# A change to a kernel

A Trainium2 kernel in Tile. Each change is traced through the code before it is run; then its result is given, and at the end why.

## The inputs

From the reference program:

~~~python
D_MODEL = 1024
BATCH = 1
SEQ = 512
DEPTH = 1
GRID_W = 64
CTX_LEN = 256
N_Q_HEADS = 8
N_KV_HEADS = 2
HEAD_DIM = 64
GROUP = N_Q_HEADS // N_KV_HEADS
ATTN_DIM = N_Q_HEADS * HEAD_DIM
KV_DIM = N_KV_HEADS * HEAD_DIM
CONV_DIM = D_MODEL - ATTN_DIM
MIX_DIM = ATTN_DIM + CONV_DIM
CONV_K = 3
OFF_K = ATTN_DIM
OFF_V = OFF_K + KV_DIM
OFF_B = OFF_V + KV_DIM
OFF_C = OFF_B + CONV_DIM
OFF_U = OFF_C + CONV_DIM
MIX_IN_DIM = OFF_U + CONV_DIM
D_FF = 2816
N_MOD = 9
ROPE_THETA = 10000.0
Q_BLOCK = 128
ATTN_SCALE = HEAD_DIM ** -0.5
EPS = 1e-6
CHUNK = 64
N_META = 16
DN_HEADS = 8
DN_DK = 128
DN_DV = 256
DN_CONV = 4
DN_QK = DN_HEADS * DN_DK
DN_V = DN_HEADS * DN_DV
SB_HEADS = 8
SB_DH = 128
SB_W = SB_HEADS * SB_DH
SB_BLOCK = 128
D_FF_2 = -(-8 * D_MODEL // (3 * 256)) * 256
PROJ_WIDTH = 2 * DN_QK + 2 * DN_V + 2 * DN_HEADS + 3 * SB_W + 2 * D_MODEL
RMS_EPS = 1e-6
L2_EPS = 1e-6
_drawn_inputs = setup_inputs
def setup_inputs(seed=0):
    out = dict(first_inputs(seed))
    for name, value in second_inputs(seed + 1).items():
        if name != "x":
            out[name + "_2"] = value
    return out
def setup_inputs(seed=0):
    import zlib
    import numpy as np
    out = dict(_drawn_inputs(seed))
    spreads = {}
    factors = {'norm_ffn1': 5.793,
     'q_norm': 8.0,
     'k_norm': 8.0,
     'attn_out_norm': 4.316,
     'conv_out_norm': 4.358,
     'norm_ffn2': 6.478,
     'norm_mix_gain_2': 4.062,
     'dn_out_norm_gain_2': 8.0,
     'sb_q_norm_gain_2': 27.492,
     'sb_k_norm_gain_2': 26.957,
     'norm_ffn_gain_2': 12.953}
    for name, (base, spread) in spreads.items():
        noise = np.random.default_rng([zlib.crc32(name.encode()), seed]).standard_normal(out[name].shape)
        drawn = base * np.exp(spread * noise) if base else spread * noise
        out[name] = __import__('jax').numpy.asarray(drawn.astype(out[name].dtype))
    for name, factor in factors.items():
        out[name] = (out[name] * factor).astype(out[name].dtype)
    return out
~~~

## The kernel

This version passes the check below. Parts that the changes do not touch are left out, as marked.

~~~python
from contextlib import ExitStack
import numpy as np
import concourse.bass as bass
import concourse.tile as tile
from concourse import mybir
F32 = mybir.dt.float32
F32R = mybir.dt.float32r
I32 = mybir.dt.int32
AF = mybir.ActivationFunctionType
ALU = mybir.AluOpType
AX = mybir.AxisListType
PSUM = bass.MemoryType.PSUM
P = 128
D = 1024
KD = 8
S = 512
C = 256
# ... lines 18 to 64 left out
    return np.ascontiguousarray(w.reshape(k // P, P, n // P, P).transpose(2, 1, 0, 3))
def prepare(inp):
    a = {k: np.asarray(v) for k, v in inp.items()}
    f = lambda v: v.reshape(-1, P).T
    cols = []
    for n, w in VEC:
        v = a[n]
        if n in ("q_norm", "k_norm"):
            v = np.concatenate([v[0], v[0]])[:, None]
        elif n in ("conv_w", "conv_q_2", "conv_k_2", "conv_v_2"):
            v = np.concatenate([f(v[0, j]) for j in range(v.shape[1])], axis=1)
        elif n in ("dn_a_log_2", "dn_dt_bias_2"):
            v = np.broadcast_to(v[0][None, :], (P, w))
        else:
            v = f(v)
        assert v.shape == (P, w), (n, v.shape)
        cols.append(v)
    eye, base, rope = consts()
    win = a["w_in_2"][0]
    d = {
        "xt": np.ascontiguousarray(a["x"][0].T.reshape(KD, P, S)),
        "ctxt": np.ascontiguousarray(a["ctx"][0].T.reshape(KD, P, C)),
        "metat": np.ascontiguousarray(a["meta_tokens_2"].T.reshape(KD, P, NM).transpose(1, 0, 2)),
        "vec": np.ascontiguousarray(np.concatenate(cols, axis=1)),
        "cst": base, "rope": rope, "eye": eye,
        "wada": np.ascontiguousarray(a["w_ada"][0]),
        "w1i": pack(a["w_ffn1_in"][0]), "w1o": pack(a["w_ffn1_out"][0]),
        "wmi": pack(a["w_mix_in"][0]), "wmo": pack(a["w_mix_out"][0]),
        "w2i": pack(a["w_ffn2_in"][0]), "w2o": pack(a["w_ffn2_out"][0]),
        "win": pack(np.concatenate([win[:, :6144], win[:, 6160:]], axis=1)),
        "wab": np.ascontiguousarray(win[:, 6144:6160].reshape(KD, P, 16).transpose(1, 0, 2)),
        "wbd": np.ascontiguousarray(a["w_branch_dn_2"][0].reshape(16, P, D)),
        "wbs": pack(a["w_branch_sb_2"][0]), "wo": pack(a["w_out_2"][0]),
        "w3i": pack(a["w_ffn_in_2"][0]), "w3o": pack(a["w_ffn_out_2"][0]),
    }
    return d
INS = ["xt", "ctxt", "metat", "vec", "cst", "rope", "eye", "wada", "w1i", "w1o", "wmi", "wmo", "w2i", "w2o",
       "win", "wab", "wbd", "wbs", "wo", "w3i", "w3o"]
class K:
    def __init__(self, tc, d, dbg=None):
        self.tc = tc
        self.nc = tc.nc
        self.d = d
        self.dbg = dbg or {}
        self.V, self.A, self.T = tc.nc.vector, tc.nc.scalar, tc.nc.tensor
    def dump(self, name, i, ap):
        if name in self.dbg:
            self.nc.sync.dma_start(self.dbg[name][i], ap)
    def vec(self, name, i=0, n=1):
        o, w = VOFF[name]
        return self.vect[:, o + i:o + i + n]
    def cs(self, name, n=P):
        o = CST.index(name) * P
        return self.cst[:, o:o + n]
    def csr(self, name):
        o = {"sl": 0, "ti": P}[name]
        return self.cstr[:, o:o + P]
    def tt(self, out, a, b, op):
        return self.V.tensor_tensor(out=out, in0=a, in1=b, op=op)
    def stt(self, out, a, s, b, op0, op1):
        return self.V.scalar_tensor_tensor(out=out, in0=a, scalar=s, in1=b, op0=op0, op1=op1)
    def ts(self, out, a, s1, op0, s2=None, op1=None):
        if op1 is None:
            return self.V.tensor_scalar(out=out, in0=a, scalar1=s1, scalar2=None, op0=op0)
        return self.V.tensor_scalar(out=out, in0=a, scalar1=s1, scalar2=s2, op0=op0, op1=op1)
    def act(self, out, a, func, bias=0.0, scale=1.0, **kw):
        return self.A.activation(out=out, in_=a, func=func, bias=bias, scale=scale, **kw)
    def split(self, h, l, src):
        self.act(h, src, AF.Copy)
        self.tt(l, src, h.bitcast(F32), ALU.subtract)
    def wload(self, ap, n, pre=None):
        raw = self.perm.tile([P, 1024], F32, name="raw", tag="raw", bufs=3)
        if pre is not None:
            pre(raw)
        else:
            dst = raw[:, :n]
            if len(ap.shape) == 3 and ap.shape[1] * ap.shape[2] == n:
                dst = dst.rearrange("p (a b) -> p a b", b=ap.shape[2])
            self.last_load = self.nc.sync.dma_start(dst, ap)
        wh = self.perm.tile([P, 1024], F32R, name="wh", tag="wh", bufs=self.NW)
# ... lines 145 to 155 stand in the diff
            jobs[i][1](loaded.pop(i))
            if bg:
                bg(i)
    def mm3(self, out, w, y, start, stop):
        outs = out if isinstance(out, list) else [out]
        ys = y if isinstance(y, list) else [y]
        for i, (a, b) in enumerate(((0, 0), (0, 1), (1, 0))):
            for o, yy in zip(outs, ys):
                self.T.matmul(o, lhsT=w[a], rhs=yy[b], start=start and i == 0, stop=stop and i == 2)
    def gemm(self, outs, ws, nk, ys, k0=0, start=True, stop=True):
        for k in range(nk):
            wh, wl = ws[k // 8]
            c = (k % 8) * P
            self.mm3(outs, (wh[:, c:c + P], wl[:, c:c + P]), ys(k0 + k), start and k == 0, stop and k == nk - 1)
    def open_mm(self, bufs=2):
        self.es_mm.close()
        self.mmb = bufs
        self.pmm = self.es_mm.enter_context(self.tc.tile_pool(name="pmm", bufs=1, space=PSUM))
    def mmtile(self):
        return self.pmm.tile([P, 1024], F32, name="mm", tag="mm", bufs=self.mmb)
    def rsqrt(self, out, v, a):
        self.act(a, v, AF.Ln)
        self.act(out, a, AF.Exp, scale=-0.5)
        self.act(a, out, AF.Square)
        self.stt(v, v, -0.5, a, ALU.mult, ALU.mult)
        self.stt(out, v, 1.5, out, ALU.add, ALU.mult)
    def rsqrt_small(self, out, v, a, b):
        self.ts(a.bitcast(I32), v.bitcast(I32), 1, ALU.logical_shift_right)
        self.ts(out.bitcast(I32), a.bitcast(I32), -1.0, ALU.mult, float(0x5F3759DF), ALU.add)
        for _ in range(3):
            self.tt(a, out, out, ALU.mult)
            self.stt(b, v, -0.5, a, ALU.mult, ALU.mult)
            self.stt(out, b, 1.5, out, ALU.add, ALU.mult)
    def pin(self, after):
        with self.tc.issue_after(after.ins):
            return self.A.preload_act_table_set(NEXP)
    def sq_add(self, f, src, lo, hi, pool, scale=1.0):
        if f == 0:
            self.act(self.acc[:, lo:hi], src, AF.Square, scale=scale)
        else:
            q = pool.tile([P, hi - lo], F32, name="sq", tag=f"sq{hi - lo}", bufs=2)
            self.act(q, src, AF.Square, scale=scale)
            self.tt(self.acc[:, lo:hi], self.acc[:, lo:hi], q, ALU.add)
    def r_from_acc(self, r, spans, pool, bank, n=D):
        v = pool.tile([P, 770], F32, name="rv", tag="tg", bufs=1 if pool.name == "m1" else 2)
        a = pool.tile([P, 770], F32, name="ra", tag="tu", bufs=2)
        for i, (ca, cr, k) in enumerate(spans):
            ps = bank()
            self.T.matmul(ps[:, :k], lhsT=self.cs("ones"), rhs=self.acc[:, ca:ca + k], start=True, stop=True)
            self.ts(v[:, cr:cr + k], ps[:, :k], 1.0 / n, ALU.mult, EPS, ALU.add)
            o = slice(cr, cr + k)
            self.rsqrt(r[:, o], v[:, o], a[:, o])
    def make_y(self, k, src, gain, dh, dl):
        self.act(dh, src, AF.Copy, scale=gain)
        self.stt(dl, src, gain, dh.bitcast(F32), ALU.mult, ALU.subtract)
    def ffn(self, kind, w_in, w_out, groups, pool, fin, bg=None, late=None):
        A_, n = kind == "A", (768 if kind == "A" else 512)
        r = self.r
        hid = {}
        gu = {}
        def ys(k):
            y, z = self.yh[k], self.yl[k]
            if kind == "A":
                return [(y[:, :512], z[:, :512]), (self.ych[k], self.ycl[k])]
            if kind == "B":
                return [(y[:, :256], z[:, :256]), (y[:, 256:514], z[:, 256:514])]
            return [(y[:, :512], z[:, :512])]
        def outs(ps):
            return {"A": [ps[:, :512], ps[:, 512:770]], "B": [ps[:, :256], ps[:, 512:770]], "C": [ps[:, :512]]}[kind]
        def scaled(ps, nm):
            t = pool.tile([P, 770], F32, name=nm, tag=nm, bufs=2)
            if kind == "A":
                self.tt(t, ps[:, :770], r, ALU.mult)
            elif kind == "B":
                v = lambda q: q.rearrange("p (a b) -> p a b", a=2)
                self.tt(v(t[:, :512]), v(ps)[:, :, :256], v(r[:, :512]), ALU.mult)
                self.V.tensor_copy(t[:, 512:514], ps[:, 768:770])
            else:
                self.tt(t[:, :512], ps[:, :512], r[:, :512], ALU.mult)
            return t
        parts = [(0, 0, 512, 512)] + ([(514, 512, 256, 513)] if A_ else [])
        def ys_main(k):
            y, z = self.yh[k], self.yl[k]
            return [(y[:, :512], z[:, :512]), (self.ych[k][:, 2:], self.ycl[k][:, 2:])]
        held = []
        def main(ws):
            ps = self.mmtile()
            self.gemm([ps[:, :512], ps[:, 514:770]], ws, KD, ys_main)
            held.append((ps, ws))
        def product(ws):
            if ws:
                ps = self.mmtile()
# ... lines 248 to 254 stand in the diff
                ps = product(ws)
                t = scaled(ps, "tg")
                for c, o, w, b in parts:
                    self.last_silu = self.act(t[:, c:c + w], t[:, c:c + w], AF.Silu, bias=0.0 if kind == "C" else t[:, b:b + 1])
                gu[f] = t
            return go
        def up(f, slot):
            def go(ws):
                ps = product(ws)
                t = scaled(ps, "tu")
                g = gu.pop(f)
                hh = pool.tile([P, n], F32R, name="hh", tag=f"hh{slot}")
                hl = pool.tile([P, n], F32R, name="hl", tag=f"hl{slot}")
                for c, o, w, b in parts:
                    if kind == "C":
                        self.tt(t[:, c:c + w], t[:, c:c + w], g[:, c:c + w], ALU.mult)
                    else:
                        self.stt(t[:, c:c + w], t[:, c:c + w], t[:, b:b + 1], g[:, c:c + w], ALU.add, ALU.mult)
                    self.split(hh[:, o:o + w], hl[:, o:o + w], t[:, c:c + w])
                hid[f] = (hh, hl)
            return go
        def out(grp, f, last):
            def go(ws):
                ps = self.mmtile()
                pieces = lambda k: [(hid[grp[k]][0][:, o:o + w], hid[grp[k]][1][:, o:o + w]) for _, o, w, _ in parts]
# ... lines 280 to 296 stand in the diff
        self.tt(dst, src, self.vec("b_ada", m * 8, 8), ALU.add)
    def ada_pe(self, m, pool, psum, own):
        ps = []
        def part(k):
            def go(ws):
                if k == 0:
                    ps.extend(psum.tile([P, 512], F32, name="ap", tag="b0", bufs=2) for _ in range(2))
                if own:
                    raw = self.perm.tile([P, 1024], F32, name="raw", tag="raw", bufs=3)
                    self.ada_dma(raw, m, k)
                    hs = []
                    for h in range(2):
                        i = 4 * (k % 2) + h
                        hs.append([pool.tile([P, 768], F32R, name=n, tag=n + str(i))[:, :512] for n in ("hh", "hl")])
                        self.split(*hs[h], raw[:, h * 512:(h + 1) * 512])
                else:
                    hs = [[w[:, h * 512:(h + 1) * 512] for w in ws[0]] for h in range(2)]
                for h in range(2):
                    for i in range(2):
                        self.T.matmul(ps[h][:4], lhsT=self.csr4[:, k, :], rhs=hs[h][i],
                                      start=k == 0 and i == 0, stop=k == KD - 1 and i == 1)
            return go
        def end(ws):
            row = pool.tile([P, 1024], F32, name="row", tag="araw", bufs=2)
            self.act(row[:4, :512], ps[0][:4], AF.Copy)
            self.V.tensor_copy(row[:4, 512:], ps[1][:4])
            tp = psum.tile([P, 512], F32, name="sb", tag="b1", bufs=2)
            t = tp[:, :32].rearrange("p (f c) -> p f c", c=4)
            for f in range(KD):
                self.T.transpose(t[:, f, :], row[:4, f * P:(f + 1) * P], self.cs("ident")[:4, :4])
            for i, dst in enumerate((self.mx, self.mc)):
                self.ada_out(m, dst[:, m, :], t[:, :, i])
                self.tt(dst[:, m, :], dst[:, m, :], t[:, :, 2 + i], ALU.add)
        w = lambda k: [] if own else [(self.d["wada"][k * P:(k + 1) * P, m * D:(m + 1) * D], 1024)]
        return [(w(k), part(k)) for k in range(KD)] + [([], end)]
    def ada_dve(self, m, pool, psum):
        n = 2 if m < 5 else 1
        acc = [pool.tile([P, 1024], F32, name="aacc", tag=f"aacc{i}", bufs=1) for i in range(n)]
        for k in range(KD):
            raw = pool.tile([P, 1024], F32, name="araw", tag="araw", bufs=2)
            self.ada_dma(raw, m, k)
            for i in range(n):
                c = self.csil[:, k, i:i + 1]
                if k == 0:
                    self.ts(acc[i], raw, c, ALU.mult)
                else:
                    self.stt(acc[i], raw, c, acc[i], ALU.mult, ALU.add)
            yield
        for i in range(n):
            dst = (self.mx, self.mc)[i]
            t = pool.tile([P, 1024], F32, name="atr", tag="araw", bufs=2)
            self.V.transpose(t, acc[i])
            rd = pool.tile([P, 32], F32, name="ard", tag="ard", bufs=2)
            self.V.tensor_reduce(out=rd, in_=t.rearrange("p (b j) -> p b j", j=32), axis=AX.X, op=ALU.add)
            ps = psum.tile([P, 512], F32, name="aps", tag="b0", bufs=2)
            self.T.matmul(ps[:, :32], lhsT=self.sel, rhs=rd, start=True, stop=True)
            for q in range(4):
                sl = slice(32 * q, 32 * q + 32)
                self.tt(dst[sl, m, :], ps[sl, :32].rearrange("p (t q) -> p t q", q=4)[:, :, q],
                        self.vec("b_ada", m * 8, 8)[sl], ALU.add)
            yield
    def ffn1(self):
        tc, nc = self.tc, self.nc
        with ExitStack() as es:
            pool = es.enter_context(tc.tile_pool(name="f1", bufs=1, side="left", reuse_waits="tile"))
            psum = es.enter_context(tc.tile_pool(name="pf1", bufs=1, space=PSUM))
            self.ctx = [pool.tile([P, C], F32, name="ctx", tag=f"ctx{k}") for k in range(KD)]
            cs = pool.tile([P, 16], F32, name="cs")
            nc.sync.dma_start(self.vect, self.d["vec"])
            nc.sync.dma_start(self.cst[:, :P], self.d["cst"][:, :P])
            self.csil = pool.tile([P, 8, 2], F32, name="csil")
            cc = self.vec("c", 0, 16)
            self.pre = self.pin(self.act(cs, cc, AF.Silu))
            self.V.tensor_copy(self.csil, cs.rearrange("p (c k) -> p k c", c=2))
            self.csr4 = pool.tile([P, 8, 4], F32R, name="csr4")
            self.split(self.csr4[:, :, :2], self.csr4[:, :, 2:], self.csil)
            self.run(self.ada_pe(1, pool, psum, False), ahead=2)
            with tc.issue_after(self.last_load.ins):
                nc.sync.dma_start(self.cst[:, P:], self.d["cst"][:, P:NPERM])
                for k in range(KD):
                    nc.sync.dma_start(self.x[k], self.d["xt"][k])
                    nc.sync.dma_start(self.ctx[k], self.d["ctxt"][k])
                self.sel = pool.tile([P, P], F32, name="sel")
                nc.sync.dma_start(self.sel, self.d["cst"][:, NPERM + P:])
            ga = pool.tile([P, 2, 8], F32, name="ga")
            self.stt(ga[:, 0], self.mx[:, 1, :], 1.0, self.vec("norm_ffn1", 0, 8), ALU.add, ALU.mult)
            self.stt(ga[:, 1], self.mc[:, 1, :], 1.0, self.vec("norm_ffn1", 0, 8), ALU.add, ALU.mult)
            for k in range(KD):
                self.make_y(k, self.x[k], ga[:, 0, k:k + 1], self.yh[k][:, :512], self.yl[k][:, :512])
                self.make_y(k, self.ctx[k], ga[:, 1, k:k + 1], self.ych[k][:, 2:], self.ycl[k][:, 2:])
            def norms(ws):
                for k in range(KD):
                    self.sq_add(k, self.x[k], 0, 512, pool)
# ... lines 390 to 401 stand in the diff
            def rest():
                for m in range(2, 9):
                    yield from self.ada_dve(m, pool, psum)
                    if m == 2:
                        self.ts(g2[:, 0], self.mx[:, 2, :], 0.5, ALU.mult)
                        self.ts(g2[:, 1], self.mc[:, 2, :], 0.5, ALU.mult)
                    if m == 4:
                        for i, mm in enumerate((self.mx, self.mc)):
# ... lines 410 to 416 stand in the diff
                self.stt(self.ctx[f], ps[:, 512:768], g2[:, 1, f:f + 1], self.ctx[f], ALU.mult, ALU.add)
                if last:
                    self.dump("x1", f, self.x[f])
                    self.dump("c1", f, self.ctx[f])
                    self.make_y(f, self.x[f], g4[:, 0, f:f + 1], self.yh[f][:, :512], self.yl[f][:, :512])
                    self.make_y(f, self.ctx[f], g4[:, 1, f:f + 1], self.ych[f][:, 2:], self.ycl[f][:, 2:])
                    for i, m in ((0, self.mx), (1, self.mc)):
                        self.split(self.ych[f][:, i:i + 1], self.ycl[f][:, i:i + 1], m[:, 3, f:f + 1])
                        self.V.tensor_copy(self.yh[f][:, 512:514], self.ych[f][:, 0:2].bitcast(F32))
                        self.V.tensor_copy(self.yl[f][:, 512:514], self.ycl[f][:, 0:2].bitcast(F32))
                    self.sq_add(f, self.x[f], 0, 512, pool)
                    self.sq_add(f, self.ctx[f], 512, 768, pool)
            self.ffn("A", self.d["w1i"], self.d["w1o"], [list(range(0, 8)), list(range(8, 15)), list(range(15, 22))],
                     pool, fin, bg, late)
            for _ in gen:
                pass
    def mixer1(self, yc):
        tc, nc = self.tc, self.nc
        r = self.r
        W = self.d["wmi"]
        with ExitStack() as es:
            pool = es.enter_context(tc.tile_pool(name="m1", bufs=1, side="left", reuse_waits="tile"))
            es_p = es.enter_context(ExitStack())
            psum = es_p.enter_context(tc.tile_pool(name="pm1", bufs=1, space=PSUM))
            tg = "s"
            rope = pool.tile([P, 2 * S], F32, name="rope")
            nc.sync.dma_start(rope, self.d["rope"])
            cos, sin = rope[:, :S], rope[:, S:]
            blk = pool.tile([P, P], F32, name="blk")
            nc.sync.dma_start(blk, self.d["cst"][:, NPERM:NPERM + P])
            bank = lambda: psum.tile([P, 512], F32, name=tg, tag=tg, bufs=2)
            self.r_from_acc(r, [(0, 0, 512), (512, 514, 256)], pool, bank)
            nc.vector.memset(r[:, 512:514], 1.0)
            ksh = [pool.tile([P, S + C], F32R, name="ksh", tag=f"ksh{g}") for g in range(2)]
            ksl = [pool.tile([P, S + C], F32R, name="ksl", tag=f"ksl{g}") for g in range(2)]
            qs = [pool.tile([P, S], F32R, name="qs", tag=f"qs{h}") for h in range(8)]
            vs = pool.tile([P, 6, 2, P], F32R, name="vs")
            at = [pool.tile([P, S], F32, name="at", tag=f"at{j}") for j in range(4)]
            tv = pool.tile([P, 770], F32, name="tv")
            sct = [cos, sin, tv[:, :S], pool.tile([P, S], F32, name="sct")]
            v2 = lambda q: q.rearrange("p (a b) -> p a b", a=2)
            def ysA(k):
                return [(self.yh[k][:, :512], self.yl[k][:, :512]), (self.ych[k], self.ycl[k])]
            def ysB(k):
                y, z = self.yh[k], self.yl[k]
                return [(y[:, :256], z[:, :256]), (y[:, 256:514], z[:, 256:514])]
            def kv_in(ws):
                ps = self.mmtile()
                self.gemm([ps[:, :512], ps[:, 512:770]], ws, KD, ysA)
                t = pool.tile([P, 770], F32, name="tg", tag="tg", bufs=1)
                self.tt(t, ps[:, :770], r, ALU.mult)
                o = pool.tile([P, 768], F32, name="ko", tag="to", bufs=2)
                self.act(o[:, :512], t[:, :512], AF.Identity, bias=t[:, 512:513])
                self.act(o[:, 512:], t[:, 514:], AF.Identity, bias=t[:, 513:514])
                return o
            def x_in(ws, out):
                ps = self.mmtile()
                self.gemm([ps[:, :256], ps[:, 512:770]], ws, KD, ysB)
                t = pool.tile([P, 770], F32, name="tg", tag="tg", bufs=1)
                self.V.tensor_copy(t[:, 512:513], ps[:, 768:769])
                self.tt(v2(t[:, :512]), v2(ps)[:, :, :256], v2(r[:, :512]), ALU.mult)
                self.act(out, t[:, :512], AF.Identity, bias=t[:, 512:513])
            def head_norm(o, n, gain):
                q = pool.tile([P, 770], F32, name="tu", tag="tu", bufs=2)
                self.act(q[:, :n], o, AF.Square)
                v = tv
                for c in range(0, n, 512):
                    w = min(512, n - c)
                    ps = bank()
                    self.T.matmul(ps[:, :w], lhsT=blk, rhs=q[:, c:c + w], start=True, stop=True)
                    self.ts(v[:, c:c + w], ps[:, :w], 1.0 / 64, ALU.mult, EPS, ALU.add)
                a = pool.tile([P, 770], F32, name="tu", tag="tu", bufs=2)
                self.rsqrt(q[:, :n], v[:, :n], a[:, :n])
                self.stt(o, o, gain, q[:, :n], ALU.mult, ALU.mult)
            def apply_rope(o):
                q = pool.tile([P, 770], F32, name="tu", tag="tu", bufs=2)[:, :512]
                self.V.stream_shuffle(q, o, [i ^ 1 for i in range(32)])
                self.tt(q, q, sin, ALU.mult)
                self.tt(o, o, cos, ALU.mult)
                self.tt(o, o, q, ALU.add)
# ... lines 497 to 506 left out
            def job_v(ws):
                o = kv_in(ws)
                for c0, n in ((0, 4), (4, 2)):
                    ps = psum.tile([P, 512], F32, name="pt", tag="t", bufs=2)
# ... lines 511 to 513 left out
                    for g in range(2):
                        self.split(vs[:, c0:c0 + n, g, 0:64], vs[:, c0:c0 + n, g, 64:128], src[:, :, g, :])
# ... lines 516 to 527 left out
            jobs = [([(W[4], 1024)], job_k), ([(W[5], 1024)], job_v)]
            jobs += [([(W[j], 1024)], job_q(j)) for j in range(4)]
            self.run(jobs)
# ... lines 531 to 533 left out
            psum = es_p.enter_context(tc.tile_pool(name="pm2", bufs=1, space=PSUM))
            tg, ns2 = "t", 1
            p2 = es.enter_context(tc.tile_pool(name="m2", bufs=1, side="right", reuse_waits="tile"))
            def unit(h, half):
                g, e, j = h // 4, h % 2, h // 2
                pr = []
                for qt in range(2):
                    q0 = (half * 2 + qt) * P
                    lq = qs[h][:, q0:q0 + P]
                    sx = psum.tile([P, 1024], F32, name="sx", tag="s2", bufs=ns2)
# ... lines 544 to 547 left out
                    self.V.tensor_reduce(out=st[:, 0:1], in_=sx[:, :768], axis=AX.X, op=ALU.max)
# ... lines 549 to 551 left out
                    self.V.reciprocal(st[:, 6:7], st[:, 3:4])
# ... lines 553 to 556 left out
                for c in range(3):
                    ps = psum.tile([P, 512], F32, name="pt", tag="t", bufs=2)
# ... lines 559 to 564 left out
                    self.split(h_, l_, ps)
                    pp.append((h_, l_))
                yield
                ps = psum.tile([P, 512], F32, name="pt", tag="t", bufs=2)
# ... lines 569 to 591 left out
            def bg(i):
                for _ in range(5):
# ... lines 594 to 618 left out
            jobs = []
            for j in range(4):
                jobs += [([(W[10 + j], 1024)], job_in("cc", j)), ([(W[14 + j], 1024)], job_in("cu", j)),
                         ([(W[6 + j], 1024)], job_in("cb", j))]
            self.run(jobs, bg)
            def normed(src, gain, dst):
                rr = pool.tile([P, 770], F32, name="to", tag="to", bufs=2)
                self.r_from_acc(rr, [(0, 0, 512)], pool, bank, n=512)
                for j in range(4):
                    t = pool.tile([P, 770], F32, name="tu", tag="tu", bufs=2)[:, :512]
                    self.stt(t, src[j], self.vec(gain, j), rr[:, :512], ALU.mult, ALU.mult)
                    self.split(*dst[j], t)
                return dst
            g7 = pool.tile([P, 8], F32, name="g7")
            self.stt(g7, self.mx[:, 7, :], 1.0, self.vec("norm_ffn2", 0, 8), ALU.add, ALU.mult)
            def job_out(ops, f, last):
                def go(ws):
                    ps = self.mmtile()
                    self.gemm([ps[:, :512]], ws, 4, lambda k: [ops[k]])
# ... lines 638 to 641 left out
                    self.stt(self.x[f], t, self.mx[:, 5, f:f + 1], self.x[f], ALU.mult, ALU.add)
                    if last:
                        self.dump("x2", f, self.x[f])
                        self.make_y(f, self.x[f], g7[:, f:f + 1], self.yh[f][:, :512], self.yl[f][:, :512])
                        for i in range(2):
                            self.split(self.yh[f][:, 512 + i:513 + i], self.yl[f][:, 512 + i:513 + i], self.mx[:, 6, f:f + 1])
# ... lines 648 to 653 left out
            def finish(ws):
                for _ in gen:
                    pass
                self.r_from_acc(ra, [(512, 0, 512)], pool, bank, n=512)
            jobs = [([(wo[f, :, 4:8, :], 512)], job_out(co, f, False)) for f in range(KD)]
            jobs.insert(4, ([], finish))
            jobs += [([(wo[f, :, 0:4, :], 512)], job_out(ao, f, True)) for f in range(KD)]
            self.run(jobs, bg)
            self.r_from_acc(self.r, [(0, 0, 512)], pool, bank)
    def ffn2(self):
        tc, nc = self.tc, self.nc
        with ExitStack() as es:
# ... lines 666 to 670 left out
            self.ts(g8, self.mx[:, 8, :], 0.5, ALU.mult)
# ... lines 672 to 684 left out
            self.V.tensor_reduce(out=self.sm, in_=ms.rearrange("p k t -> p t k"), axis=AX.X, op=ALU.add)
    def mixer2(self, upto):
        tc, nc, d = self.tc, self.nc, self.d
        es = ExitStack()
        with es:
# ... lines 690 to 730 left out
            self.V.tensor_copy(R[:, :NM], r1[:, :NM])
# ... lines 732 to 740 left out
            def projT(ws, out, m=P, mm=self.mmtile):
                ps = mm()
                self.gemm([ps[:, :264], ps[:, 512:776]], ws, KD, ysT)
                self.tt(v2(out[:m]), v2(ps)[:m, :, :264], v2(R)[:m], ALU.mult)
            def projX(ws, out, mm=self.mmtile):
                ps = mm()
                self.gemm([ps[:, :512]], ws, KD, ysX)
# ... lines 748 to 752 left out
            def job_ab(ws):
# ... lines 754 to 761 left out
                self.V.tensor_copy(ab[:, :4], ps[:, :64].rearrange("p (c x) -> p c x", c=4))
                self.V.tensor_copy(ab[:16, 4], ps[:16, 64:80])
# ... lines 764 to 797 left out
            self.V.tensor_copy(col[:, :, :4], ps[:, :10].rearrange("p (a c) -> p a c", a=2)[:, :, :4])
            self.V.tensor_copy(col[:16, :, 4:], ps[:16, :10].rearrange("p (a c) -> p a c", a=2)[:, :, 4:])
# ... lines 800 to 802 left out
            def job_k(h):
                def go(ws):
                    ps = mT()
                    self.gemm([ps[:, :264], ps[:, 512:776]], ws, KD, ysT)
# ... lines 807 to 809 left out
                    self.split(v2(hh), v2(hl), src)
# ... lines 811 to 818 left out
                    self.V.tensor_copy(nk[:, 4:], col[:, 1, 4:])
# ... lines 820 to 824 left out
            def job_q(h):
                def go(ws):
                    ps = mX()
                    self.gemm([ps[:, :512]], ws, KD, ysX)
# ... lines 829 to 839 left out
                    self.split(hh, hl, t)
                    heads[h]["q"] = (hh, hl)
                return go
            def job_sv(h):
                def go(ws):
                    ps = mT()
                    self.gemm([ps[:, :264], ps[:, 512:776]], ws, KD, ysT)
# ... lines 847 to 853 left out
                    self.split(vh[:, :4], vl[:, :4], ps.rearrange("p (c x) -> p c x", c=4))
                    ps = q1.tile([P, 512], F32, name="z", tag="z", bufs=2)
                    self.T.transpose(ps[:16, :P], t[:, 512:], self.cs("ident"))
                    self.split(vh[:16, 4], vl[:16, 4], ps[:16, :P])
# ... lines 858 to 863 left out
            def sb_head(h):
# ... lines 865 to 871 left out
                def first(j):
# ... lines 873 to 885 left out
                    self.split(lkh, lkl, lk)
# ... lines 887 to 896 left out
                    wh = p1.tile([P, 512], F32R, name="wh", tag="wh", bufs=2)[:m, c0:]
# ... lines 898 to 911 left out
                self.split(osb[h][0], osb[h][1], pv)
# ... lines 913 to 919 left out
            jobs = [([(None, 1024, pre_ab)], job_ab)]
            for h in range(9):
                if h > 0:
                    jobs += [([], lambda ws, h=h: [None for _ in sb_head(h - 1)])]
                if h < 8:
                    heads[h] = {}
                    jobs += [([(Wn[56 + h], 1024)], job_k(h)), ([(Wn[48 + h], 1024)], job_q(h)),
                             ([(Wn[64 + h], 1024)], job_sv(h))]
                jobs += [job_g(h)] if h < 5 else [job_g(f) for f in range(5, 8)] if h == 8 else []
            self.run(jobs, ahead=2)
            es_1.close()
            self.open_mm()
            def job_bs(f):
                def go(ws):
# ... lines 934 to 937 left out
                    self.gemm([ps[:, :512]], ws, KD, lambda k: [osb[k]])
# ... lines 939 to 942 left out
            if upto <= 4:
                self.run(jobs_bs)
# ... lines 945 to 972 left out
            for f in range(KD):
                self.split(mgh[f], mgl[f], ms[f])
            def job_wo(f):
                def go(ws):
                    ps = self.mmtile()
                    self.gemm([ps[:, :512]], ws, KD, lambda k: [(mgh[k], mgl[k])])
# ... lines 979 to 983 left out
            self.run([([(d["wo"][f], 1024)], job_wo(f)) for f in range(KD)])
    def delta(self, es, eg, gl, kdl, beta, g5, bd, first, free, tail, last):
# ... lines 986 to 995 left out
        def tile_(tag, n, bufs=1, dt=F32):
# ... lines 997 to 1039 left out
        def prep(h):
# ... lines 1041 to 1130 left out
            self.V.tensor_copy(XQ[:68].rearrange("p (c i) -> p c i", i=32), X[:68].rearrange("p (i c) -> p c i", c=8))
# ... lines 1132 to 1238 left out
        def gated(h):
            s = st[h]
            og = []
            for half in range(2):
# ... lines 1243 to 1249 left out
                self.split(gh, gl_, z)
# ... lines 1251 to 1268 left out
        def step(gen):
            return ([], lambda ws: [None for _ in gen()])
# ... lines 1271 to 1279 left out
        jobs = kq(0) + [step(lambda: prep(0))] + vv(0) + first[:4] + [step(lambda: inverse(0)), step(lambda: scan(0))]
        jobs += first[4:] + [([], free_osb)]
        for h in range(1, 10):
            g, b = h - 1, h - 2
            bj = [([(w_b(b, i), 1024)], job_b(b, i)) for i in range(2)] if 0 <= b else []
            if h == 9:
                jobs += bj
                continue
            if h < 8:
                jobs += kq(h) + [step(lambda h=h: prep(h))]
            if g > 0:
                jobs += [step(lambda g=g: inverse(g))] + vv(g) + [step(lambda g=g: scan(g))]
            jobs += bj
            jobs += [([(Wn[32 + 2 * g + i], 1024)], job_z(g, i)) for i in range(2)]
            jobs += [([], lambda ws, g=g: gated(g))]
            if h == 8:
                jobs += tail
        self.run(jobs, ahead=2)
    def ffn3(self):
        tc, nc = self.tc, self.nc
        with ExitStack() as es:
            pool = es.enter_context(tc.tile_pool(name="f3", bufs=1, side="left", reuse_waits="tile"))
            psum = es.enter_context(tc.tile_pool(name="pf3", bufs=1, space=PSUM))
            self.r_from_acc(self.r, [(0, 0, 512)], pool, lambda: psum.tile([P, 512], F32, name="sb"))
# ... lines 1304 to 1308 left out
    def body(self, upto=9):
        tc, nc = self.tc, self.nc
        with ExitStack() as es:
            perm = self.perm = es.enter_context(tc.tile_pool(name="perm", bufs=1, side="left", reuse_waits="tile"))
# ... lines 1313 to 1321 left out
            self.mx = perm.tile([P, 9, 8], F32, name="mx")
            self.mc = perm.tile([P, 5, 8], F32, name="mc")
# ... lines 1324 to 1327 left out
            pyc = yc.enter_context(tc.tile_pool(name="yc", bufs=1, side="right", reuse_waits="tile"))
            self.ych = [pyc.tile([P, 2 + C], F32R, name=f"ych{k}", tag=f"ych{k}") for k in range(KD)]
            self.ycl = [pyc.tile([P, 2 + C], F32R, name=f"ycl{k}", tag=f"ycl{k}") for k in range(KD)]
# ... lines 1331 to 1333 left out
            pre = self.pin(self.last_silu)
            with tc.issue_after(pre.ins):
# ... lines 1336 to 1341 left out
            pre = self.pin(self.last_silu)
            with tc.issue_after(pre.ins):
# ... lines 1344 to 1359 left out
~~~

## The check

Each version is built for the chip and then run in the instruction-level simulator with its race detector on. The run must end, and the outputs must be finite and agree with the reference within bounds. A version can fail by a data race, a semaphore race, a deadlock, NaN or inf, wrong values, a read of memory that it has not written, or a refusal by the build. The simulator fills memory that was never written with NaN and refuses most reads of bytes that still belong to an earlier tile. Tile gives a tile its slot at its first write; tiles of one tag take their slots in the order in which the code first writes them, while other ready work may be reordered; a deadlock over slots is found when the kernel is built.

## Change 1, to the kernel above

~~~diff
--- before.py
+++ after.py
@@ -145,11 +145,13 @@
         wl = self.perm.tile([P, 1024], F32R, name="wl", tag="wl", bufs=self.NW)
         self.split(wh[:, :n], wl[:, :n], raw[:, :n])
         return wh, wl
-    def run(self, jobs, bg=None, ahead=1):
+    def run(self, jobs, bg=None, ahead=1, pre=()):
         loaded = {}
         def load(i):
             if i < len(jobs) and i not in loaded:
                 loaded[i] = [self.wload(*l) for l in jobs[i][0]]
+        for i in pre:
+            load(i)
         for i in range(len(jobs)):
             for j in range(i, i + ahead + 1):
                 load(j)
@@ -248,7 +250,7 @@
                 self.gemm(outs(ps), ws, KD, ys)
             else:
                 ps, ws = held.pop(0)
-                self.gemm([ps[:, 512:514]], ws, KD, lambda k: [(self.ych[k][:, :2], self.ycl[k][:, :2])])
+                self.gemm([ps[:, 512:514]], ws, KD, lambda k: [tuple(t[:, k, :] for t in self.shift)])
             return ps
         def gate(f):
             def go(ws):
@@ -280,17 +282,18 @@
                 self.gemm([ps[:, o:o + w] for _, o, w, _ in parts], ws, len(grp), pieces)
                 fin(f, ps, last)
             return go
-        jobs = []
+        jobs, pre = [], []
         for gi, grp in enumerate(groups):
             for i, f in enumerate(grp):
                 lg, lu = [(w_in[f], 1024)], [(w_in[NF + f], 1024)]
                 if late and f == 0:
-                    jobs += [(lg, main), (lu, main)] + late + [([], gate(f)), ([], up(f, i))]
+                    pre = [len(late), len(late) + 1]
+                    jobs += late + [(lg, main), (lu, main), ([], gate(f)), ([], up(f, i))]
                 else:
                     jobs += [(lg, gate(f)), (lu, up(f, i))]
             for f in range(KD):
                 jobs.append(([(w_out[f, :, grp[0]:grp[-1] + 1, :], len(grp) * P)], out(grp, f, gi == len(groups) - 1)))
-        self.run(jobs, bg)
+        self.run(jobs, bg, pre=pre)
     def ada_dma(self, raw, m, k):
         self.nc.sync.dma_start(raw, self.d["wada"][k * P:(k + 1) * P, m * D:(m + 1) * D])
     def ada_out(self, m, dst, src):
@@ -390,12 +393,15 @@
                     self.sq_add(k, self.ctx[k], 512, 768, pool)
                 self.r_from_acc(self.r, [(0, 0, 512), (512, 514, 256)], pool, lambda: psum.tile([P, 512], F32, name="sb", tag="b1", bufs=2))
             def shift(ws):
+                self.shift = [pool.tile([P, KD, 2], F32R, name="sh") for _ in range(2)]
+                for i, m in ((0, self.mx), (1, self.mc)):
+                    self.split(*(t[:, :, i] for t in self.shift), m[:, 0, :])
                 for k in range(KD):
-                    for i, m in ((0, self.mx), (1, self.mc)):
-                        self.split(self.ych[k][:, i:i + 1], self.ycl[k][:, i:i + 1], m[:, 0, k:k + 1])
+                    for y, t in zip((self.ych, self.ycl), self.shift):
+                        self.V.tensor_copy(y[k][:, :2], t[:, k, :].bitcast(F32))
                 self.act(self.cstr[:, 0:P], self.cs("sl"), AF.Copy)
                 self.act(self.cstr[:, P:2 * P], self.cs("ti"), AF.Copy)
-            late = [([], norms)] + self.ada_pe(0, pool, psum, True) + [([], shift)]
+            late = self.ada_pe(0, pool, psum, True) + [([], norms), ([], shift)]
             nc.vector.memset(self.r[:, 512:514], 1.0)
             g2 = pool.tile([P, 2, 8], F32, name="g2")
             g4 = pool.tile([P, 2, 8], F32, name="g4")
@@ -410,7 +416,7 @@
                             self.stt(g4[:, i], mm[:, 4, :], 1.0, self.vec("norm_mix", 0, 8), ALU.add, ALU.mult)
             gen = rest()
             def bg(i):
-                if i > len(late):
+                if i > len(late) + 2:
                     next(gen, None)
             def fin(f, ps, last):
                 self.stt(self.x[f], ps[:, :512], g2[:, 0, f:f + 1], self.x[f], ALU.mult, ALU.add)
~~~

### Trace

1. The diff, hunk by hunk.
 - `run` gains `pre=()` and loads the listed jobs before the loop. This touches tags `raw` (bufs 3), `wh` and `wl` (bufs `NW`).
 - `product`'s held branch takes its rhs from `self.shift`, `[P, 2]` per k, instead of `ych`/`ycl` columns 0:2. Output is `ps[:, 512:514]`.
 - `ffn` puts `late` ahead of the two `main` jobs, with `pre` pointing at those jobs.
 - `shift` makes two `[P, KD, 2]` F32R tiles named `sh` in pool `f1`, splits `mx`/`mc` row 0 into them, and copies to `ych`/`ycl`. `norms` moves behind `ada_pe(0)`.
 - `bg` begins at `i > len(late) + 2`.

2. `run` with `pre`. `ada_pe` returns 8 parts plus `end`, so `len(late)` is 9 + 2 = 11 and `pre = [11, 12]`. Both loads happen before job 0. In the loop, `load(11)` and `load(12)` meet `i not in loaded` as false, so neither loads twice. At i=11 `loaded.pop(11)` hands over its pair, and at i=12 the same. After a pop, `load(j)` only runs for j at or above the new i, so 11 is not loaded again. Each late job has an empty list and yields `[]`, which `go(ws)` with `own=True` and `norms(ws)` accept. Indices agree.

3. Do the early loads starve the raw or weight slots? The two preloaded raws are read by their `split` at once, which frees them for the eight `raw` tiles of `ada_pe(0)`. With `own=True`, `ada_pe` writes `hh{i}`/`hl{i}` of pool `f1`, not `wh`/`wl`. So two `wh`/`wl` pairs stay held across the late jobs, which is also what the earlier version did through `held`. At i=12, `load(13)` is an empty list, and i=13 asks for job 14, `([], up(f, i))`, also empty. `NW` is not printed, but the number held has not grown. No fault here.

4. Order of the norm data. `norms` writes `acc` and then `r`; the first reader of `r` is `scaled` in `gate(0)`, job 13, after job 9. `end` takes an `sb` tile on tag `b1` with bufs=2, and `norms` then takes two more; each is consumed by its own readers before the third is needed. `memset` of `r[:, 512:514]` does not overlap the spans (0:512, 514:770). That closes.

5. PSUM in the held products. `main` writes `ps[:, :512]` (bank 0) and `ps[:, 514:770]` (bank 1), reading `ych[k][:, 2:]`, written by `make_y` before the run. Then `product` starts a new group at `ps[:, 512:514]`, in bank 1. `first_mm` clears the bits of that bank, not its data, as the Trainium skill's PSUM page states; the 514:770 group is already complete, so nothing accumulates onto it again. Two `mm` tiles are held with `mmb` 2, and `gate(0)`/`up(0)` each release one. Good.

6. The `bg` shift. The generator needs 10 yields for m=2 (8 + 2), and `g2` is set on the 11th `next`. The first `next` is at i=14, so the 11th is at i=24. Group 0 ends its gate/up jobs at i = 13 + 15 = 28; the first `out` is i=29. `g2` is thus written before `fin` reads it. `g4` comes on the 31st `next`, i=44; the last group's outs start after 29 + 8 + 14 + 8 + 14 = 73. Both arrive in time.

7. Shapes and operands of the shift. `m[:, 0, :]` is `[P, 8]`; `t[:, :, i]` is `[P, 8]` with step 2. The `act` writes F32R and the `tt` subtracts `h.bitcast(F32)`, as in `split` elsewhere. The copies into `y[k][:, :2]` read `t[:, k, :].bitcast(F32)`, two adjacent elements, SBUF to SBUF. The matmul rhs `t[:, k, :]` is `[P, 2]` with unit step. Both columns are written (i=0 from `mx`, i=1 from `mc`) before any copy. Values already rounded by the split are carried unchanged. Operands are legal.

8. Where do the two `sh` tiles live? The line is `self.shift = [pool.tile([P, KD, 2], F32R, name="sh") for _ in range(2)]`. No `tag` is given and no `bufs`, and both calls carry the same name. The pool is opened by `tc.tile_pool(name="f1", bufs=1, ...)`. Tiles of a default tag made by one repeated call share the tag's slots, so both belong to one tag with one slot. By contrast the neighbouring lists, such as `tag=f"ctx{k}"`, give each element its own tag.

9. Is one slot enough, i.e. is tile 0 dead before tile 1 is first written? The first trip is `self.split(t0[:, :, 0], t1[:, :, 0], mx[:, 0, :])`. It runs `self.act(h, src, AF.Copy)`: the first write to tile 0, which takes the slot. Next is `self.tt(l, src, h.bitcast(F32), ALU.subtract)`: the first write to tile 1, and at the same time a read of tile 0. Tile 1 needs the slot released by tile 0, and tile 0's release depends on all its accessors, among them this very `tt`. The instruction would wait on itself.

10. Could the reader list of tile 0 be shorter? No: the second trip (i=1) writes `t0[:, :, 1]`, eight copies read `t0[:, k, :]`, and the two `product` gemms at jobs 13 and 14 read both tiles for every k. So tile 0 is wanted long after tile 1's first write. No reordering helps, since the `tt` reads tile 0 as its own operand.

11. Weighing. The slot cycle on `sh` is independent of schedule and is met while slots are allotted, before anything is simulated. The preload, the norm move, the PSUM groups and the `bg` offset all check out. The forecast is that the build finds a deadlock over the single `sh` slot; the remaining doubt is whether the builder gives the two same-named tiles separate tags.

Verdict before the run: it deadlocks (chance of passing: 7 in 100).

### Result

The version deadlocked.

~~~text
DeadlockException: Deadlock detected!
Tile wh_692 (needed by I-694, InstActivation from kernel.py::131) is waiting for a slot of tag 'wh' (without tag= or offset=, a tile's tag is its name) of pool 'perm' (bufs=3); all of that tag's slots are held by wh_292, wh_298, wh_646.
Tile sh_495 (needed by I-497, InstTensorTensor from kernel.py::123) is waiting for a slot of tag 'sh' (without tag= or offset=, a tile's tag is its name) of pool 'f1' (bufs=1); all of that tag's slots are held by sh_494.
Tile raw_885 (needed by I-886, InstDMACopy from kernel.py::143) is waiting for a slot of tag 'raw' (without tag= or offset=, a tile's tag is its name) of pool 'perm' (bufs=3); all of that tag's slots are held by raw_690, raw_753, raw_822.
Tile mm_696 (needed by I-697, InstMatmult from kernel.py::166) is waiting for a slot of tag 'mm' (without tag= or offset=, a tile's tag is its name) of pool 'pmm' (bufs=2); all of that tag's slots are held by mm_518, mm_567.
If the tiles on a line above must be live at the same time, raise bufs= for their tag or give some of them another tag.
  line 1362, in kernel: with _tile.TileContext(nc) as tc:
~~~

## Trying a fix

Step 9 of the trace found this fault. In the message's second Tile line, I-497 is the subtract of `split` at kernel.py::123; it needs sh_495 while sh_494, its own operand, fills the only slot (`bufs=1`) of tag 'sh' in pool 'f1'. The wh, raw and mm lines name later work queued behind it.

~~~diff
--- before.py
+++ after.py
@@ -394,5 +394,5 @@
                 self.r_from_acc(self.r, [(0, 0, 512), (512, 514, 256)], pool, lambda: psum.tile([P, 512], F32, name="sb", tag="b1", bufs=2))
             def shift(ws):
-                self.shift = [pool.tile([P, KD, 2], F32R, name="sh") for _ in range(2)]
+                self.shift = [pool.tile([P, KD, 2], F32R, name="sh", tag=f"sh{i}") for i in range(2)]
                 for i, m in ((0, self.mx), (1, self.mc)):
                     self.split(*(t[:, :, i] for t in self.shift), m[:, 0, :])
~~~

With tags `sh0` and `sh1` the subtract's output has its own slot, and both tiles can live until the two held products have read them. The cost is one more slot of 64 bytes per partition before padding. The waits on wh, raw and mm should clear once `gate(0)` and `up(0)` run. The preload order and the moved `norms` job were never simulated, so a small doubt stays. Chance of passing: 88 in 100.

The patched version passed the check.

The pass confirms that separate tags remove the cycle and that the waits on `wh`, `raw` and `mm` clear with it; the patched version was not run on a chip. The patch cures the fault for the check, adds no order and keeps the whole change, at the price of one more small slot in `f1`. The preload, the job order and the moved `norms` passed only together, so none is proven alone.

## Why change 1 failed

The rule that decides the case is printed in the message: without `tag=` or `offset=`, a tile's tag is its name. An instruction that reads one tile while it first writes another needs a slot for each. Before the change, `split` wrote straight into `self.ych[k]` and `self.ycl[k]`, which `body` makes with the tags `ych{k}` and `ycl{k}`, so both halves always had a slot.

On a chip. The build stops while the instructions are being ordered, so no program exists and nothing reaches a chip.

The trace in hindsight. The forecast of a deadlock was right, and steps 8 and 9 decided it. Recounted, `len(late)` is 11, the 11th `next` falls at i=24 before the first `out` at i=29, and the last group's outs begin at 73.

Step 11's doubt, whether the two same-named tiles get separate tags, is settled: they do not. Step 3 rested on an unprinted `NW`; the message prints `bufs=3` for `wh`. The patched version keeps the preload, job order, PSUM groups and `bg` offset, so steps 2 to 7 agree with its pass.

To carry over. When a change makes several tiles without `tag=` or `offset=`, check whether they share a name and so a tag, and whether that tag has as many slots as tiles that must be live at once. With `bufs=1`, an instruction that reads one and first writes the other can never get its slot.
